# A change to a kernel

A Trainium2 kernel in raw Bass. Each change is traced through the code before it is run; then its result is given, and at the end why.

## The inputs

From the reference program:

~~~python
D_MODEL = 1024
BATCH = 1
SEQ = 1024
DEPTH = 2
GRID_W = 64
CTX_LEN = 256
HEAD_DIM = 64
ROPE_THETA = 10000.0
NORM_EPS = 1e-6
Q_BLOCK = 128
MIX_WIDTH = D_MODEL
A_HEADS = (MIX_WIDTH // 2) // (2 * HEAD_DIM)
A_QK = A_HEADS * 2 * HEAD_DIM
A_VDIM = 2 * HEAD_DIM
A_WIDTH = A_HEADS * A_VDIM
B_HEADS = (MIX_WIDTH // 2) // HEAD_DIM
B_WIDTH = B_HEADS * HEAD_DIM
NA_ROWS = 8
NA_COLS = 16
EVEN_IN = 2 * A_QK + A_WIDTH + 3 * B_WIDTH
C_HEADS = (MIX_WIDTH // 2) // HEAD_DIM
C_KV_HEADS = 2
C_REP = C_HEADS // C_KV_HEADS
C_Q = C_HEADS * HEAD_DIM
C_KV = C_KV_HEADS * HEAD_DIM
WINDOW = 128
D_HEADDIM = 64
D_INNER = MIX_WIDTH // 2
D_HEADS = D_INNER // D_HEADDIM
D_GROUPS = 2
D_HPG = D_HEADS // D_GROUPS
D_STATE = 128
D_CONV = 5
D_XBC = D_INNER + 2 * D_GROUPS * D_STATE
SSD_CHUNK = 128
ODD_IN = C_Q + 2 * C_KV + D_XBC + D_INNER + 2 * D_HEADS
N_EXPERTS = 16
EXPERT_FF = D_MODEL
CAPACITY_FACTOR = 2
~~~

The reference program's inputs, by name, type and shape:

~~~text
x: float32 [1, 1024, 1024]
c: float32 [1, 1024]
ctx: float32 [1, 256, 1024]
c_ctx: float32 [1024]
l0_w_mod: float32 [1024, 6144]
l0_b_mod: float32 [6144]
l0_g_pre_mix: float32 [1024]
l0_g_post_mix: float32 [1024]
l0_g_pre_ffn: float32 [1024]
l0_g_post_ffn: float32 [1024]
l0_w_in: float32 [1024, 3072]
l0_w_out: float32 [1024, 1024]
l0_lam_q1: float32 [64]
l0_lam_k1: float32 [64]
l0_lam_q2: float32 [64]
l0_lam_k2: float32 [64]
l0_subln_g: float32 [128]
l0_rpb: float32 [8, 15, 31]
l0_w_router: float32 [1024, 16]
l0_w_gate: float32 [16, 1024, 1024]
l0_w_up: float32 [16, 1024, 1024]
l0_w_down: float32 [16, 1024, 1024]
l1_w_mod: float32 [1024, 6144]
l1_b_mod: float32 [6144]
l1_g_pre_mix: float32 [1024]
l1_g_post_mix: float32 [1024]
l1_g_pre_ffn: float32 [1024]
l1_g_post_ffn: float32 [1024]
l1_w_in: float32 [1024, 2320]
l1_w_out: float32 [1024, 1024]
l1_sinks: float32 [8]
l1_conv_w: float32 [5, 1, 1024]
l1_conv_b: float32 [1024]
l1_a_log_f: float32 [8]
l1_a_log_b: float32 [8]
l1_dt_bias_f: float32 [8]
l1_dt_bias_b: float32 [8]
l1_d_skip: float32 [8]
l1_gnorm_g: float32 [512]
l1_w_router: float32 [1024, 16]
l1_w_gate: float32 [16, 1024, 1024]
l1_w_up: float32 [16, 1024, 1024]
l1_w_down: float32 [16, 1024, 1024]
~~~

## The kernel

This version passes the check below. Parts that the changes do not touch are left out, as marked.

~~~python
from contextlib import ExitStack
import math
import concourse.bass as bass
from concourse import mybir
F32 = mybir.dt.float32
I32 = mybir.dt.int32
U32 = mybir.dt.uint32
ALU = mybir.AluOpType
ACT = mybir.ActivationFunctionType
AX = mybir.AxisListType
P = 128
BANK = 512
D = 1024
KD = D // P
SEQ, CTX = 1024, 256
NTX, NTC = SEQ // P, CTX // P
# ... lines 17 to 22 left out
HD = 64
START = 1
SCALE = HD ** -0.5
class Signals:
# ... lines 27 to 29 left out
    def new(self):
        self.count += 1
        return self.stack.enter_context(self.nc.semaphore(f"signal{self.count}"))
# ... lines 33 to 47 left out
class Stage:
# ... lines 49 to 53 left out
    def sb(self, name, shape, dt=F32):
        return self.stack.enter_context(self.nc.sbuf_tensor(f"{self.name}_{name}", shape, dt))
    def ps(self, name, shape, dt=F32):
        return self.stack.enter_context(self.nc.psum_tensor(f"{self.name}_{name}_ps", shape, dt))
    def sem(self, name):
        s = Stage.signals.take()
        self.sems.append(s)
        return s
    def renew(self, sp):
        Stage.signals.renew(sp)
    def pool_sem(self, K, name):
        return K.stack.enter_context(self.nc.semaphore(f"{self.name}_{name}"))
# ... lines 66 to 69 left out
class Ahead:
    def __init__(self, nc, K, name, side=None):
        self.nc, self.K, self.name, self.side, self.stack = nc, K, name, side, ExitStack()
    def __enter__(self):
        return self
    def sb(self, name, shape, dt=F32):
        return self.stack.enter_context(self.nc.sbuf_tensor(f"{self.name}_{name}", shape, dt, side=self.side))
    def sem(self, name):
        return Stage.signals.take()
# ... lines 79 to 83 left out
        self.eng, self.sem, self.before, self.base, self.n = eng, sem, 0, 0, 0
# ... lines 85 to 89 left out
        self.before, self.n, self.per = self.before + self.n, 0, per
# ... lines 91 to 109 left out
class FirstLoads(Ahead):
    SLOTS = 4
# ... lines 112 to 139 left out
class RestOfModulation:
    SLOTS = 4
    def __init__(self, nc, st, K, rest, accs, name="mod", places=None, w_in=None):
# ... lines 143 to 148 left out
        self.bias = st.sb(name + "_bias", [P, len(rest), BANK])
# ... lines 150 to 158 left out
        for a, (_, b_mod, _) in enumerate(self.rest):
# ... lines 160 to 171 left out
    def add_bias(self, dve, a, j):
# ... lines 173 to 175 left out
        self.nc.vector.tensor_tensor(self.rows[strip(j), a, :], self.accs[a % len(self.accs)][strip(j), :], self.bias[strip(j), a, :], ALU.add).then_inc(self.added, 1)
# ... lines 177 to 197 left out
class AttentionAhead(Ahead):
    PREP = [(which, list(range(j, min(j + 4, NT)))) for which in range(2) for j in range(0, NT, 4)]
    def __init__(self, nc, K, proj, rope, subln_g, lam_vectors):
        super().__init__(nc, K, "attn_a_ahead", side="right")
        sb, sem = self.sb, self.sem
# ... lines 203 to 207 left out
        self.rope_in, self.const_in, self.rope_done, self.t_done, self.t_out, self.dve_step, self.pool_step = (sem(n) for n in (
# ... lines 209 to 211 left out
    def load_constants(self, eng):
# ... lines 213 to 215 left out
        for j, vec in enumerate(self.lam_vectors):
            eng.dma_start(self.lv[:, j, :], vec.rearrange("(a n) -> a n", a=1).broadcast_to([P, HD])).then_inc(self.const_in, 16)
# ... lines 218 to 230 left out
    def turn(self, pe, T, at):
        which, tiles = self.PREP[at]
        rotated, raw = ((self.qr, self.q), (self.kr, self.k))[which]
        pe.wait_ge(self.rope_done, START + 2)
        if at >= 2:
            pe.wait_ge(self.t_out, START + at - 1)
# ... lines 237 to 239 left out
    def turned(self, act, T, at):
        which, tiles = self.PREP[at]
        act.wait_ge(self.t_done, START + at + 1)
        to = (self.qT, self.kT)[which][0][:, tiles[0] * P:(tiles[-1] + 1) * P]
        self.nc.scalar.activation(to, T[at % 2][:, 0:len(tiles), :].rearrange("p a b -> p (a b)"), ACT.Copy,
                                  scale=SCALE if which == 0 else 1.0).then_inc(self.t_out, 1)
def project(nc, K, begun, following, res, mod, w_in, proj, window_bias):
    ROUNDS = w_in.shape[1] // BANK
    SLOTS, ORDER, PAIRS = FirstLoads.SLOTS, FirstLoads.ORDER, FirstLoads.HALF
# ... lines 249 to 253 left out
    with Stage(nc, "proj0") as st:
# ... lines 255 to 263 left out
        gate, bias, cond_rows = K.gate, ob[:, 1, 0], ob[:, 1, 1]
# ... lines 265 to 267 left out
        T = tp[0]
# ... lines 269 to 276 left out
        copied = st.pool_sem(K, "copied")
# ... lines 278 to 286 left out
        with nc.Block() as block:
# ... lines 288 to 307 left out
            def _(pool):
# ... lines 309 to 313 left out
                for first, source in ((0, begun.sources[0]), (SEQ, begun.sources[1])):
                    pool.dma_start(res[first:first + source.shape[0], :], source).then_inc(copied, 16)
# ... lines 316 to 318 left out
                pool.wait_ge(copied, 32)
            @block.scalar
            def _(act):
                def evacuate(i):
                    cond = ORDER[i] // NTX
                    act.wait_ge(tp_done, START + i + 1)
                    for k in range(HALF, KD):
                        a = nc.scalar.activation(hT[:, k, ORDER[i] * P:(ORDER[i] + 1) * P], tp[i % 2][1][:, k - HALF, :], ACT.Identity,
                                                 bias=shift[:, cond, k:k + 1], scale=gain[:, cond, k:k + 1])
                    a.then_inc(ha_done, 1)
                def normed(i):
                    s = i % SLOTS
                    act.wait_ge(xt_in[s], START + 16 * (i // SLOTS + 1))
                    nc.scalar.activation(sq[:], xt[:, s], ACT.Square, scale=D ** -0.5, accum_out=ms[:, i:i + 1]).then_inc(ms_done, 1)
# ... lines 333 to 338 left out
                    nc.scalar.activation(xn[:, i % 2], xt[:, s], ACT.Copy, scale=ms[:, i:i + 1]).then_inc(xn_done, 1)
                def keep(b):
                    act.wait_ge(mm_done, START + b * STEPS + 1)
                    after(act, dve_out, 3 * b)
                    nc.scalar.activation(kept[:, 0], X[b % 2][:, left], ACT.Copy).then_inc(act_out, 1)
                    act.wait_ge(mm_done, START + b * STEPS + 2)
                    nc.scalar.activation(kept[:, 1], Z[:, left], ACT.Copy).then_inc(act_out, 1)
                    act.wait_ge(mm_done, START + b * STEPS + 3)
                    nc.scalar.activation(kept[:, 2], X[b % 2][:, left], ACT.Copy).then_inc(act_out, 1)
                def last_quarter(b):
# ... lines 349 to 352 left out
                    nc.scalar.activation(ob[:, b % 2, 1, left], X[b % 2][:, left], ACT.Copy).then_inc(act_out, 1)
# ... lines 354 to 358 left out
                for j in range(GROUPS):
                    act.dma_start(bias[strip(j), :], begun.b_mod[j * BANK:(j + 1) * BANK].rearrange("(a n) -> a n", a=1).broadcast_to([2, BANK])).then_inc(bias_in, 16)
# ... lines 361 to 474 left out
            def _(dve):
# ... lines 476 to 519 left out
                nc.vector.memset(bias, 0.0).then_inc(cleared, 1)
# ... lines 521 to 528 left out
                nc.vector.tensor_tensor(cond_rows, acc[:], bias, ALU.add).then_inc(cond_rows_done, 1)
# ... lines 530 to 557 left out
class Constants:
    def __init__(self, nc, stack):
        self.stack = stack
        self.ident = stack.enter_context(nc.sbuf_tensor("ident", [P, P], F32))
        self.neg_half = stack.enter_context(nc.sbuf_tensor("neg_half", [P, 16], F32))
        self.gate = stack.enter_context(nc.sbuf_tensor("cond_gate", [P, 2, KD], F32))
        self.eps = stack.enter_context(nc.sbuf_tensor("eps", [P, 16], F32))
        with Stage(nc, "const") as st:
            filled = st.sem("filled")
            with nc.Block() as block:
                @block.gpsimd
                def _(pool):
                    nc.gpsimd.memset(self.neg_half[:], -0.5).then_inc(filled, 1)
                    nc.gpsimd.memset(self.eps[:], EPS).then_inc(filled, 1)
                    nc.gpsimd.memset(self.ident[:], 0.0).then_inc(filled, 1)
# ... lines 573 to 576 left out
def rotate_pairs(eng, link, src, dst, cos, sin, t1, t2):
    pair = src[:, 0:NTX, :].rearrange("p t (n two) -> p t n two", two=2)
# ... lines 579 to 585 left out
def differential_attention(nc, K, first, following, proj, layer_idx, out, rest):
    H = 4
    V0 = 2 * BANK
    LAM_INIT = 0.8 - 0.6 * math.exp(-0.3 * layer_idx)
    ITEMS = H * NT
    AHEAD = 3
    SLOTS = 3
# ... lines 593 to 597 left out
    def rounds(t):
        first, n = (0, NT) if t < NTX else (NTX, NTC)
        return [list(range(j, min(j + 4, first + n))) for j in range(first, first + n, 4)]
    PREP = first.PREP
# ... lines 602 to 604 left out
    chunk_at, turn_at = [0], [len(PREP)]
# ... lines 606 to 608 left out
    with Stage(nc, "attn_a") as st:
# ... lines 610 to 617 left out
        aT = st.sb("aT", [P, NT, P])
# ... lines 619 to 624 left out
        nmx = st.sb("nmx", [P, SLOTS, 2])
# ... lines 626 to 628 left out
        S = [[st.ps(f"s{s}{m}", [P, BANK]) for m in range(2)] for s in range(2)]
        T = [st.ps(f"t{s}", [P, 4, P]) for s in range(2)]
        O = st.ps("o", [P, BANK])
        const_in, rope_done, t_done, t_out, q_in, k_in = first.const_in, first.rope_done, first.t_done, first.t_out, first.q_in, first.k_in
        (s_done, r_done, c_done, a_done, o_done, o_out, lam_sum, lam_exp, dve_step, pool_step) = (st.sem(n) for n in (
            "s_done r_done c_done a_done o_done o_out lam_sum lam_exp dve_step pool_step").split())
        v_in = [st.sem(f"v_in{s}") for s in range(2)]
        copied = [st.sem(f"copied{m}") for m in range(2)]
# ... lines 637 to 641 left out
        with nc.Block() as block:
            @block.sync
            def _(sp):
                def load_qk(h):
                    if h >= 2:
                        sp.wait_ge(t_done, START + turn_at[(h - 2) * NT + len(PREP) + 1])
                    first.load_qk(sp, h)
                def load_v(h):
                    if h >= 2:
                        sp.wait_ge(o_done, START + (h - 1) * NT)
# ... lines 652 to 666 left out
            def _(pool):
                link = Link(pool, pool_step)
                def rotate(h, sources):
                    s = h % 2
                    for src, dst, loaded in sources:
                        pool.wait_ge(loaded[s], START + 16 * (h // 2 + 1))
                        pool.wait_ge(t_done, START + turn_at[(h - 1) * NT] if h >= 2 else START + len(PREP))
                        rotate_pairs(nc.gpsimd, link, src[s], dst, cos, sin, t1, t2)
                        pool.sem_inc(rope_done, 1)
                def normalise(h, first=0, end=NT):
                    s, n = h % 2, end - first
                    part = ob[:, s, first:end]
                    pool.wait_ge(o_out, START + h * NT + end)
# ... lines 680 to 697 left out
            def _(act):
                act.wait_ge(lam_sum, START + 1)
                nc.scalar.activation(ls[:], ls[:], ACT.Exp).then_inc(lam_exp, 1)
                def prep_out(h, which, tiles, at):
# ... lines 702 to 704 left out
                    nc.scalar.activation(to, T[at % 2][:, 0:len(tiles), :].rearrange("p a b -> p (a b)"), ACT.Copy,
                                         scale=SCALE if which == 0 else 1.0).then_inc(t_out, 1)
                def exp(n, m):
                    s, w = n % SLOTS, keys(n % NT)[1]
                    act.wait_ge(copied[m], START + chunk_at[n + 1])
                    if n >= SLOTS:
                        act.wait_ge(c_done, START + n - SLOTS + 1)
                    nc.scalar.activation(e[:, s, m, 0:w], e[:, s, m, 0:w], ACT.Exp, bias=nmx[:, s, m:m + 1], scale=-1.0,
                                         accum_out=sums[:, s, m:m + 1]).then_inc(exp_done[m], 1)
                def transposed(n, j):
                    tiles, at = rounds(n % NT)[j], turn_at[n] + j
                    act.wait_ge(t_done, START + at + 1)
                    nc.scalar.activation(aT[:, tiles[0]:tiles[-1] + 1, :], T[at % 2][:, 0:len(tiles), :], ACT.Copy).then_inc(t_out, 1)
                def output(n):
                    h, t = divmod(n, NT)
                    act.wait_ge(o_done, START + n + 1)
# ... lines 721 to 724 left out
                    nc.scalar.activation(sq[:, n % 2], O[:, 0:P], ACT.Square, scale=r[:, n % 4, 0:1],
                                         accum_out=ms[:, h % 2, t:t + 1]).then_inc(o_out, 1)
# ... lines 727 to 751 left out
            def _(dve):
# ... lines 753 to 759 left out
                def copy(n, j, m):
# ... lines 761 to 763 left out
                    if j >= 1:
                        dve.wait_ge(copied[m], START + i)
                    elif n >= SLOTS:
                        dve.wait_ge(a_done, START + n - SLOTS + 1)
                    nc.vector.tensor_scalar(e[:, s, m, c:c + w], S[i % 2][m][:, 0:w], -1.0, nmx[:, s, m:m + 1] if j else None,
                                            ALU.mult, ALU.min, accum_out=nmx[:, s, m:m + 1]).then_inc(copied[m], 1)
                def reciprocals(n):
                    for m in range(2):
                        dve.wait_ge(exp_done[m], START + n + 1)
                    if n >= 4:
                        dve.wait_ge(o_out, START + n - 3)
# ... lines 775 to 779 left out
                def combine(n):
# ... lines 781 to 783 left out
                    if n >= 2:
                        dve.wait_ge(t_done, START + turn_at[n - 2] + len(rounds((n - 2) % NT)))
# ... lines 786 to 814 left out
            def _(pe):
                def prepare(h, which, tiles, at):
# ... lines 817 to 823 left out
                    pe.wait_ge(t_out, START + at - 1)
# ... lines 825 to 827 left out
                def score(n, j):
                    h, t = divmod(n, NT)
                    i, first, (c, w) = chunk_at[n] + j, keys(t)[0], chunks(t)[j]
                    if j == 0:
                        pe.wait_ge(t_out, START + (turn_at[(h - 1) * NT + len(PREP) + 1] if h else len(PREP)))
                    if i >= 2:
                        for m in range(2):
                            pe.wait_ge(copied[m], START + i - 1)
# ... lines 836 to 839 left out
                def turn_round(n, j):
# ... lines 841 to 843 left out
                    pe.wait_ge(t_out, START + at - 1)
# ... lines 845 to 848 left out
                def weigh_values(n, j):
# ... lines 850 to 852 left out
                    pe.wait_ge(t_out, START + turn_at[n] + j + 1)
                    if j == 0 and n >= 1:
                        pe.wait_ge(o_out, START + n)
                    last = rounds(t)[-1][-1]
                    for kt in rounds(t)[j]:
                        mm = nc.tensor.matmul(O[:, 0:P], aT[:, kt, :], v[:, h % 2, kt, :], start=(kt * P == keys(t)[0]), stop=(kt == last))
                    if kt == last:
                        mm.then_inc(o_done, 1)
# ... lines 861 to 884 left out
class WindowBias:
# ... lines 886 to 894 left out
    def spread(self, sp):
# ... lines 896 to 898 left out
        for h in range(8):
            last = 1 if h == 7 else 0
            sp.dma_start(table[:, h * 15 * LINE:(h + 1) * 15 * LINE + last], zeros[:, 0:15 * LINE + last]).then_inc(self.cleared, 16)
# ... lines 902 to 941 left out
class BandAhead(Ahead):
# ... lines 943 to 947 left out
    def load_qk(self, sp):
        for h2 in range(2):
            sp.dma_start(self.q[:, 0:NTX, h2 * HD:(h2 + 1) * HD], self.rows[:, 0:NTX, h2 * 4 * HD:(h2 * 4 + 1) * HD]).then_inc(self.q_in, 16)
        sp.dma_start(self.k[:], self.rows[:, :, BANK:BANK + P]).then_inc(self.k_in, 16)
class MixAhead(Ahead):
# ... lines 953 to 961 left out
    def load_chunk(self, eng, k, to, done):
        if k in self.from_rows or self.from_turned[0]:
            eng.dma_start(to[:], self.w_out[k * P:(k + 1) * P, :]).then_inc(done, 16)
        else:
            for m in range(2):
                first = (m * 4 + k) * HD
                eng.dma_start(to[m * HD:(m + 1) * HD, :], self.w_out[first:first + HD, :]).then_inc(done, 16)
# ... lines 969 to 971 left out
def local_attention(nc, K, kind, proj, lines=None, sinks=None, first=None, following=None):
    near = kind == "near"
    PAIRS = 4
    NL = 5 if near else 3
    W = NL * P + CTX
    NQ = NT if near else NTX
    ITEMS = PAIRS * NQ
    AHEAD = 3
    SLOTS = 4
    CLASSES = 5 if near else 3
    HEADS = 2 if near else 1
# ... lines 983 to 988 stand in the diff
        if t >= NTX:
            return 0
        return {0: 0, 1: 1, 6: 3, 7: 4}.get(t, 2) if near else {0: 0, 7: 2}.get(t, 1)
    def span(t):
# ... lines 993 to 998 stand in the diff
        ctx = max(c, NL * P)
        return local + ([(ctx, SEQ + ctx - NL * P, c + w - ctx)] if c + w > ctx else [])
# ... lines 1001 to 1008 stand in the diff
    PREP = Q_PREP + K_PREP if near else Q_PREP
    FIRST = [] if near else Q_PREP + K_PREP
    def tile(n):
        return (n + NTX) % NQ if near else n % NQ
    def prep_of(n):
        i, t = divmod(n, NQ)
        return [PREP[t - 1]] if i + 1 < PAIRS and 1 <= t <= len(PREP) else []
    chunk_at, turn_at = [0], [len(FIRST)]
    for n in range(ITEMS):
        chunk_at.append(chunk_at[n] + len(chunks(tile(n))))
        turn_at.append(turn_at[n] + len(rounds(tile(n))) + len(prep_of(n)))
    def prepared(i):
        return turn_at[(i - 1) * NQ + len(PREP) + 1] if i else len(FIRST)
    def turned_by(engine, at):
        return (at + 1 - engine) // 2
    with Stage(nc, "attn_" + kind) as st:
        v = st.sb("v", [P, BUFS, NT, P])
        if near:
            q, k = [first.q, st.sb("q", [P, NT, P])], [first.k, st.sb("k", [P, NT, P])]
            qT, kT = [first.qT, st.sb("qT", [P, ROWS])], [first.kT, st.sb("kT", [P, ROWS])]
        else:
            q, k = [first.q, st.sb("q1", [P, NT, P])], [first.k]
# ... lines 1031 to 1052 stand in the diff
        rows = proj.rearrange("(t p) n -> p t n", p=P)
        if near:
            bias_in = [[st.sem(f"bias_in{s}{cls}") for cls in range(CLASSES)] for s in range(2)]
            PARTS = [(h2, cls, a) for h2 in range(2) for cls in range(CLASSES) for a in range(2)]
        else:
            sunk = st.sem("sunk")
            sink = st.sb("sink", [P, 2, PAIRS])
            nsink = st.sb("nsink", [P, 2, PAIRS])
# ... lines 1061 to 1065 left out
        def outside(eng, link, engine, s):
            for cls in range(CLASSES):
                for a in range(2):
                    at = bias_rows(cls, a)[0]
                    for x, y in ((0, at * GRID), ((at + 8) * GRID, NL * P)):
                        if y > x:
                            link(engine.memset(bias[a * GRID:(a + 1) * GRID, s, :, cls, x:y], NEG))
        def bias_parts(eng, i, parts):
            s = i % 2
            for h2, cls, a in parts:
                at, rel = bias_rows(cls, a)
                first = (i * 2 * 15 + h2 * 15 + rel) * GRID
                eng.dma_start(bias[a * GRID:(a + 1) * GRID, s, h2, cls, at * GRID:(at + 8) * GRID],
                              lines[:, first:first + 8 * GRID]).then_inc(bias_in[s][cls], 16)
        with nc.Block() as block:
            @block.sync
            def _(sp):
                def load_qk(i):
                    s = i % 2
                    if i >= (3 if near else 2):
                        sp.wait_ge(t_done, START + prepared(i - 2))
                    if near:
                        sp.dma_start(q[s][:], rows[:, :, Q0 + i * P:Q0 + (i + 1) * P]).then_inc(q_in[s], 16)
                        sp.dma_start(k[s][:], rows[:, :, K0 + i * P:K0 + (i + 1) * P]).then_inc(k_in[s], 16)
                    else:
                        for h2 in range(2):
                            at = Q0 + (h2 * PAIRS + i) * HD
                            sp.dma_start(q[s][:, 0:NQ, h2 * HD:(h2 + 1) * HD], rows[:, 0:NQ, at:at + HD]).then_inc(q_in[s], 16)
                def load_bias(i):
                    if i >= 2:
                        for m in range(2):
                            sp.wait_ge(copied[m], START + chunk_at[(i - 1) * NQ])
                    bias_parts(sp, i, PARTS if i else PARTS[:len(PARTS) // 2])
                def load_v(i):
                    if i >= 2:
                        sp.wait_ge(o_done, START + (i - 1) * NQ)
# ... lines 1102 to 1122 left out
            def _(pool):
                link = Link(pool, pool_step)
                if near:
                    for s in range(2):
                        link(nc.gpsimd.memset(bias[:, s, :, :, NL * P:W], 0.0))
# ... lines 1128 to 1130 left out
                else:
                    link(nc.gpsimd.memset(bias[:], 0.0))
                    def after_query(cls, c):
                        link(nc.gpsimd.affine_select(out=bias[:, 0, 0, cls, c * P:(c + 1) * P], in_=bias[:, 0, 0, cls, c * P:(c + 1) * P],
                                                     compare_op=ALU.is_ge, fill=NEG, base=0, pattern=[[-1, P]], channel_multiplier=1))
                    def before_query(cls, c):
                        link(nc.gpsimd.affine_select(out=bias[:, 0, 0, cls, c * P:(c + 1) * P], in_=bias[:, 0, 0, cls, c * P:(c + 1) * P],
                                                     compare_op=ALU.is_ge, fill=NEG, base=0, pattern=[[1, P]], channel_multiplier=-1))
                    after_query(0, 1)
                    link(nc.gpsimd.memset(bias[:, 0, 0, 0, 2 * P:3 * P], NEG))
                    before_query(1, 0)
                    after_query(1, 2)
                    link(nc.gpsimd.memset(bias[:, 0, 0, 2, 0:P], NEG))
# ... lines 1144 to 1152 left out
                    for n in range(ITEMS):
                        sink_column(n)
            def copy_turned(eng, at, to, tiles, scale):
                here = T[at % 3][:, 0:tiles, :].rearrange("p a b -> p (a b)")
                if at % 2 == 0:
                    eng.wait_ge(t_done, START + at + 1)
                    nc.scalar.activation(to, here, ACT.Copy, scale=scale).then_inc(t_out[0], 1)
                else:
                    eng.wait_ge(t_done, START + at + 1)
                    nc.vector.tensor_scalar(to, here, scale, None, ALU.mult).then_inc(t_out[1], 1)
            def prep_out(eng, i, which, tiles, at):
                to = (qT[i % 2], kT[i % BUFS])[which][:, tiles[0] * P:(tiles[-1] + 1) * P]
                copy_turned(eng, at, to, len(tiles), SCALE if which == 0 else 1.0)
# ... lines 1166 to 1171 stand in the diff
                def exp(n, m):
                    s, (first, end) = n % SLOTS, span(tile(n))
                    act.wait_ge(copied[m], START + chunk_at[n + 1])
                    if n >= SLOTS:
                        act.wait_ge(r_done, START + n - SLOTS + 1)
                    if not near:
                        act.wait_ge(sunk, START + n + 1)
# ... lines 1179 to 1189 stand in the diff
                    if at % 2 == 0:
                        prep_out(act, 0, which, tiles, at)
                for n in range(AHEAD - 1):
                    exp(n, 0)
                    exp(n, 1)
# ... lines 1195 to 1202 stand in the diff
                            turned(act, n, j)
                    if waiting:
                        exp(ahead, waiting.pop(0))
                    if 3 in mine:
                        turned(act, n, 3)
                    for m in waiting:
                        exp(ahead, m)
                    for which, tiles in prep_of(n):
# ... lines 1211 to 1217 stand in the diff
                def scores(n, j, m):
                    s, (c, w) = n % SLOTS, chunks(tile(n))[j]
                    i, pair = chunk_at[n] + j, n // NQ
                    dve.wait_ge(s_done, START + i + 1)
                    if n % NQ == 0 and j == 0 and m == 0 and pair < (2 if near else PAIRS):
                        dve.wait_ge(ready, START + (1, 3)[pair] if near else START + 1)
                    if near and tile(n) in (0, 1, 2, 6, 7) and j == 0 and m == 0:
                        dve.wait_ge(bias_in[pair % 2][bias_class(tile(n))], START + 16 * 4 * (pair // 2 + 1))
                    if j >= 1:
                        dve.wait_ge(copied[m], START + i)
                        first = nmx[:, s, m:m + 1]
                    else:
# ... lines 1230 to 1238 stand in the diff
                    if n >= 4:
                        dve.wait_ge(o_out, START + n - 3)
                    nc.vector.reciprocal(r[:, n % 4, :], sums[:, n % SLOTS, :]).then_inc(r_done, 1)
                    dve.wait_ge(r_done, START + n + 1)
# ... lines 1243 to 1250 stand in the diff
                for n in range(AHEAD):
                    if near and n == NTC:
                        outside(dve, link, nc.vector, 0)
                    for j in range(len(chunks(tile(n)))):
                        scores(n, j, 0)
                        scores(n, j, 1)
                reciprocals(0)
                for n in range(ITEMS):
                    ahead = n + AHEAD
                    todo = list(range(len(chunks(tile(ahead))))) if ahead < ITEMS else []
                    mine = [j for j in range(len(rounds(tile(n)))) if (turn_at[n] + j) % 2 == 1]
# ... lines 1262 to 1271 left out
                    if n + 1 < ITEMS:
# ... lines 1273 to 1276 left out
                    for which, tiles in prep_of(n):
                        at = turn_at[n + 1] - 1
                        if at % 2 == 1:
                            prep_out(dve, n // NQ + 1, which, tiles, at)
                output(ITEMS - 1)
            @block.tensor
            def _(pe):
                def slot_free(at):
                    if at >= 3:
                        pe.wait_ge(t_out[(at - 3) % 2], START + (at - 3) // 2 + 1)
                def prepare(i, which, tiles, at):
                    if which == 0:
                        pe.wait_ge(q_in[i % 2], START + (16 * ((i + 1) // 2) if near else 32 * (i // 2 + 1)))
                        src = q[i % 2]
                    else:
                        pe.wait_ge(k_in[i % BUFS], START + (16 * ((i + 1) // 2) if near else 16))
                        src = k[i % BUFS]
                    slot_free(at)
                    for j, t in enumerate(tiles):
                        mm = nc.tensor.transpose(T[at % 3][:, j, :], src[:, t, :], K.ident[:])
                    mm.then_inc(t_done, 1)
                def score(n, j):
                    i, t = n // NQ, tile(n)
                    at, (c, w) = chunk_at[n] + j, chunks(t)[j]
                    if n % NQ == 0 and j == 0:
                        for s in range(2):
                            after(pe, t_out[s], turned_by(s, prepared(i)))
                    if at >= 2:
                        for m in range(2):
                            pe.wait_ge(copied[m], START + at - 1)
                    for to, first, width in runs(t, c, w):
                        for m in range(2):
                            mm = nc.tensor.matmul(S[at % 2][m][:, to - c:to - c + width], qT[i % 2][m * HD:(m + 1) * HD, t * P:(t + 1) * P],
                                                  kT[i % BUFS][m * HD:(m + 1) * HD, first:first + width], start=True, stop=True)
                    mm.then_inc(s_done, 1)
                def turn_round(n, j):
                    at = turn_at[n] + j
                    if j == 0:
# ... lines 1315 to 1338 stand in the diff
                    for j in range(len(chunks(tile(n)))):
                        score(n, j)
                for n in range(ITEMS):
                    ahead = n + AHEAD
                    todo = list(range(len(chunks(tile(ahead))))) if ahead < ITEMS else []
                    turns = len(rounds(tile(n)))
                    for j in range(min(turns, 3)):
                        turn_round(n, j)
                    for j in todo:
# ... lines 1348 to 1354 stand in the diff
                        weigh_values(n, j)
def mix_out(nc, name, K, first, tiles, mixed, mod, g_post, g_pre, res, normed, moe, listed, down=None):
    HALF = KD // 2
    ROWS0 = first.from_rows[0] * P
    STEPS = 7
    PAIRS = tiles // 2
    SEQUENCE = [t for p in range(NTX // 2) for t in (p, p + NTX // 2)] + list(range(NTX, tiles))
    ORDER = list(first.from_turned) + list(first.from_rows)
    left, right = slice(0, BANK), slice(BANK, D)
    with Stage(nc, name) as st:
# ... lines 1365 to 1387 left out
        nmx = st.sb("nmx", [P, 1])
# ... lines 1389 to 1393 left out
        TO = st.ps("to", [P, HALF, P])
        TX = [st.ps(f"tx{h}", [P, 4, P]) for h in range(2)]
        X = [st.ps(f"x{s}", [P, BANK]) for s in range(2)]
        Z, W = st.ps("z", [P, BANK]), st.ps("w", [P, BANK])
        L = st.ps("l", [P, BANK])
        (wr_in, late_in, vec_in, vec_done, to_done, o_out, mm_done, act_out, dve_out, cols_done, sums_done, ms1, rs1, r_done, x_done, ms2, rs2, xn_done, tx_done, hv, ha,
         strips_done, strips_out, l_done, mx_done, ex_done, aff_done, at_done, af_done, filled, zeros_in, dve_step, pool_step) = (st.sem(n) for n in (
             "wr_in late_in vec_in vec_done to_done o_out mm_done act_out dve_out cols_done sums_done ms1 rs1 r_done x_done ms2 rs2 xn_done tx_done hv ha "
# ... lines 1402 to 1408 left out
        def listed_at(n):
            group, tile = divmod(SEQUENCE[n], NTX // 2)
# ... lines 1411 to 1415 left out
        with nc.Block() as block:
# ... lines 1417 to 1471 left out
            def _(act):
                def keep(p, i, bank, step):
                    act.wait_ge(mm_done, START + STEPS * p + step + 1)
                    after(act, dve_out, 3 * p)
                    nc.scalar.activation(part[:, i], bank[:], ACT.Copy).then_inc(act_out, 1)
                def last_quarter(p):
# ... lines 1478 to 1482 left out
                    nc.scalar.activation(y[:, n % 4, left], X[p % 2][:], ACT.Copy).then_inc(act_out, 1)
                def square_y(n):
# ... lines 1485 to 1488 left out
                    nc.scalar.activation(sq[:], y[:, n % 4], ACT.Square, scale=D ** -0.5, accum_out=ms[:, n % 2, 0:1]).then_inc(ms1, 1)
                def square_x(n):
                    act.wait_ge(x_done, START + n + 1)
                    nc.scalar.activation(sq[:], xr[:, n % 2, :], ACT.Square, scale=D ** -0.5, accum_out=ms[:, n % 2, 1:2]).then_inc(ms2, 1)
                def scaled(n):
# ... lines 1494 to 1497 left out
                    nc.scalar.activation(xn[:, slot, :], xr[:, slot, :], ACT.Copy, scale=rs[:, slot, 1:2]).then_inc(xn_done, 1)
# ... lines 1499 to 1510 left out
                def exp(n):
                    act.wait_ge(mx_done, START + n + 1)
                    nc.scalar.activation(ex[:], L[:, 0:E], ACT.Exp, bias=nmx[:], accum_out=es[:]).then_inc(ex_done, 1)
                def copy_strips(n):
                    act.wait_ge(strips_done, START + n + 1)
                    after(act, l_done, n)
                    nc.scalar.activation(strips[:], TX[1][:, 0, :], ACT.Copy).then_inc(strips_out, 1)
# ... lines 1518 to 1557 left out
            def _(dve):
                link = Link(dve, dve_step)
                top, low = [w[k] for k in ORDER[:HALF]], [w[k] for k in ORDER[HALF:]]
                def turned_rows(n):
# ... lines 1562 to 1565 left out
                    dve.sem_inc(o_out, 1)
# ... lines 1567 to 1616 left out
                def largest(n):
                    dve.wait_ge(l_done, START + n + 1)
                    nc.vector.tensor_reduce(nmx[:], L[:, 0:E], AX.X, ALU.max, negate=True).then_inc(mx_done, 1)
# ... lines 1620 to 1690 left out
            def _(pe):
                def turn_rows(n):
                    pe.wait_ge(o_in[n % 2], START + 16 * (n // 2 + 1))
                    if n >= 1:
                        pe.wait_ge(o_out, START + n)
# ... lines 1696 to 1698 left out
                def step(p, i):
# ... lines 1700 to 1708 left out
                    elif i == 1:
                        if p == 0 and w_late:
                            pe.wait_ge(late_in, START + 16)
                        pe.wait_ge(o_out, START + 2 * p + 1)
# ... lines 1713 to 1766 left out
                def turn_affinity(n):
                    pe.wait_ge(aff_done, START + n + 1)
                    nc.tensor.transpose(L[0:E, P:2 * P], ex[:], K.ident[:]).then_inc(at_done, 1)
# ... lines 1770 to 1822 left out
        self.nc, self.K, self.with_ctx = nc, K, with_ctx
# ... lines 1824 to 1830 left out
        self.first = st.sb("first", [P, E])
# ... lines 1832 to 1863 left out
        first, second = self.lane(0), self.lane(1)
# ... lines 1865 to 1887 left out
class FrontAhead(Ahead):
    SLOTS = 3
# ... lines 1890 to 1937 left out
def experts(nc, name, K, with_ctx, listed, normed, mod, g_pre, w_gate, w_up, w_down, moe, following, out=None, down=None, last_third=None):
# ... lines 1939 to 1943 left out
    with Stage(nc, name) as st:
# ... lines 1945 to 1997 left out
        with nc.Block() as block:
# ... lines 1999 to 2121 left out
            def _(act):
# ... lines 2123 to 2139 left out
                def square(t):
                    act.wait_ge(m_in[t % M_SLOTS], START + 16 * (t // M_SLOTS + 1))
                    after(act, ms_done, t)
                    nc.scalar.activation(sq[:], m[:, t % M_SLOTS, :], ACT.Square, scale=D ** -0.5, accum_out=ms[:, t:t + 1]).then_inc(ms_done, 1)
                with act.Fori(0, E - 1 if ends else E) as e:
# ... lines 2145 to 2149 left out
                    nc.scalar.activation(y[:, 0:BANK], Y[0][:], ACT.Copy, scale=wt[:]).then_inc(ya, 1)
                    if with_ctx:
                        act.wait_ge(yc_done, START + e + 2)
                        nc.scalar.activation(yc[:], YC[:, 0:D // 4], ACT.Copy, scale=wtc[:]).then_inc(yc_out, 1)
                if down:
                    closing.store(act)
                if ends:
# ... lines 2157 to 2163 left out
                    for h in range(2):
                        act.wait_ge(row_done, START + h + 1)
                        nc.scalar.activation(sq[:, h * BANK:(h + 1) * BANK], y[:, h * BANK:(h + 1) * BANK], ACT.Square, scale=D ** -0.5,
                                             accum_out=last_ms[:, h:h + 1]).then_inc(row_ms, 1)
# ... lines 2168 to 2319 left out
class Kept:
    def __init__(self, nc, stack):
        def sb(name, shape):
            return stack.enter_context(nc.sbuf_tensor(f"kept_{name}", shape, F32))
# ... lines 2324 to 2329 left out
def front(nc, K, kept, first, res, proj, moe):
    SLOTS = FrontAhead.SLOTS
# ... lines 2332 to 2337 left out
    with Stage(nc, "front") as st:
# ... lines 2339 to 2358 left out
        T = [tp[0][0], tp[0][1], tp[1][0]]
# ... lines 2360 to 2373 left out
        with nc.Block() as block:
# ... lines 2375 to 2420 left out
            def _(act):
# ... lines 2422 to 2430 left out
                def evacuate(t):
                    act.wait_ge(tp_done, START + t + 1)
                    for k in range(4, KD):
                        a = nc.scalar.activation(hT[:, k, t * P:(t + 1) * P], tp[t % 2][1][:, k - 4, :], ACT.Identity,
                                                 bias=shift[:, t // NTX, k:k + 1], scale=gain[:, t // NTX, k:k + 1])
# ... lines 2436 to 2617 left out
def scan(nc, K, kept, w_in, proj, d_skip, gnorm_g, rope, out, following):
# ... lines 2619 to 2631 left out
    seen, ends = {}, {}
# ... lines 2633 to 2639 left out
    with Stage(nc, "scan") as st:
# ... lines 2641 to 2646 left out
        last = st.sb("last", [P, 2, H8])
# ... lines 2648 to 2668 left out
        ST, OF, YD, F = (st.ps(n, [P, BANK]) for n in ("st", "of", "yd", "f"))
# ... lines 2670 to 2677 left out
        w_sem, k_in, q_out, o_out = ([st.sem(f"{n}{s}") for s in range(2)] for n in ("w_in", "k_in", "q_out", "o_out"))
# ... lines 2679 to 2685 left out
        def rotate(eng, link, t, done):
            s = t % 2
            pair = qk[:, s, :].rearrange("p (h n two) -> p h n two", two=2, n=HD)
# ... lines 2689 to 2954 left out
        K = Constants(nc, stack)
# ... lines 2956 to 3019 left out
~~~

## The check

Each version is built for the chip and then run in the instruction-level simulator with its race detector on. The run must end, and the outputs must be finite and agree with the reference within bounds. A version can fail by a data race, a semaphore race, a deadlock, NaN or inf, wrong values, a read of memory that it has not written, or a refusal by the build. The simulator fills memory that was never written with NaN and refuses most reads of bytes that still belong to an earlier tile.

## Change 1, to the kernel above

~~~diff
--- before.py
+++ after.py
@@ -983,6 +983,7 @@
     BUFS = 2 if near else 1
     Q0, K0, V0 = (NEAR_Q, NEAR_Q + BANK, NEAR_Q + 2 * BANK) if near else (0, 512, 640)
     BIG = 3.0e38
+    FACTOR = None
     def start(t):
         return min(max(t - NL // 2, 0), NTX - NL)
     def bias_class(t):
@@ -993,6 +994,8 @@
         return (0, W) if t < NTX else (NL * P, W)
     def chunks(t):
         first, end = span(t)
+        if not near:
+            return [(0, NL * P), (NL * P, CTX)]
         return [(c, min(BANK, end - c)) for c in range(first, end, BANK)]
     def runs(t, c, w):
         local = [(c, start(t) * P + c, min(c + w, NL * P) - c)] if c < NL * P else []
@@ -1001,8 +1004,10 @@
     def rounds(t):
         seen = [(c * P, start(t) + c) for c in range(NL)] if t < NTX else []
         seen += [(NL * P + c * P, NTX + c) for c in range(NTC)]
-        every = [(m, c, vt, n == 0, n == len(seen) - 1) for n, (c, vt) in enumerate(seen) for m in range(2)]
+        every = [(m, c, vt, n == 0, n == len(seen) - 1) for n, (c, vt) in enumerate(seen) for m in range(2)] + [FACTOR]
         return [every[j:j + 4] for j in range(0, len(every), 4)]
+    def factor_of(n):
+        return len([entry for group in rounds(tile(n)) for entry in group]) - 1
     MOST = 2 * (NL + NTC)
     Q_PREP = [(0, list(range(j, min(j + 4, NQ)))) for j in range(0, NQ, 4)]
     K_PREP = [(1, list(range(j, min(j + 4, NT)))) for j in range(0, NT, 4)]
@@ -1031,22 +1036,20 @@
             qT, kT = [st.sb(f"qT{s}", [P, NQ * P]) for s in range(2)], [st.sb("kT", [P, ROWS])]
         bias = st.sb("bias", [P, BUFS, HEADS, CLASSES, W])
         e = st.sb("e", [P, SLOTS, 2, W + 1])
-        aT = st.sb("aT", [P, MOST, P])
+        aT = st.sb("aT", [P, MOST + 1, P])
         turned_out = following.turned
-        rT = st.sb("rT", [P, 2, P])
         nmx = st.sb("nmx", [P, SLOTS, 2])
         sums = st.sb("sums", [P, SLOTS, 2])
         r = st.sb("r", [P, 4, 2])
         rw = st.sb("rw", [P, 4, 2, HD])
         S = [[st.ps(f"s{s}{m}", [P, BANK]) for m in range(2)] for s in range(2)]
         T = [st.ps(f"tr{s}", [P, 4, P]) for s in range(3)]
-        O = st.ps("o", [P, 2, 2, P])
+        O = st.ps("o", [P, 2, P])
         (ready, s_done, r_done, rw_done, t_done, o_done, o_out, pool_step, dve_step, const_in) = (st.sem(n) for n in (
             "ready s_done r_done rw_done t_done o_done o_out pool_step dve_step const_in").split())
         q_in, k_in, v_in = ([st.sem(f"{n}{s}") for s in range(2)] for n in ("q_in", "k_in", "v_in"))
         if not near:
             q_in[0], k_in[0] = first.q_in, first.k_in
-        rT_done = st.sem("rT_done")
         copied = [st.sem(f"copied{m}") for m in range(2)]
         exp_done = [st.sem(f"exp_done{m}") for m in range(2)]
         t_out = [st.sem(f"t_out{s}") for s in range(2)]
@@ -1166,6 +1169,8 @@
             def turned(eng, n, j):
                 seen = rounds(tile(n))[j]
                 to = aT[:, 4 * j:4 * j + len(seen), :].rearrange("p a b -> p (a b)")
+                if FACTOR in seen and n >= 1:
+                    eng.wait_ge(o_out, START + n)
                 copy_turned(eng, turn_at[n] + j, to, len(seen), 1.0)
             @block.scalar
             def _(act):
@@ -1179,11 +1184,6 @@
                         end = W + 1
                     nc.scalar.activation(e[:, s, m, first:end], e[:, s, m, first:end], ACT.Exp, bias=nmx[:, s, m:m + 1], scale=-1.0,
                                          accum_out=sums[:, s, m:m + 1]).then_inc(exp_done[m], 1)
-                def turned_factor(n):
-                    act.wait_ge(o_done, START + n + 1)
-                    if n >= 2:
-                        act.wait_ge(o_out, START + n - 1)
-                    nc.scalar.activation(rT[:, n % 2, :], O[:, n % 2, 1, :], ACT.Copy).then_inc(rT_done, 1)
                 if near:
                     bias_parts(act, 0, PARTS[len(PARTS) // 2:])
                 for at, (which, tiles) in enumerate(FIRST):
@@ -1195,8 +1195,6 @@
                 for n in range(ITEMS):
                     ahead = n + AHEAD - 1
                     waiting = [m for m in range(2) if ahead < ITEMS]
-                    if n >= 1:
-                        turned_factor(n - 1)
                     mine = [j for j in range(len(rounds(tile(n)))) if (turn_at[n] + j) % 2 == 0]
                     for j in mine:
                         if j < 3:
@@ -1211,7 +1209,6 @@
                         at = turn_at[n + 1] - 1
                         if at % 2 == 0:
                             prep_out(act, n // NQ + 1, which, tiles, at)
-                turned_factor(ITEMS - 1)
             @block.vector
             def _(dve):
                 link = Link(dve, dve_step)
@@ -1230,9 +1227,13 @@
                         first = BIG if near else nsink[:, m, pair:pair + 1]
                         if n >= SLOTS:
                             dve.wait_ge(t_done, START + turn_at[n - SLOTS] + len(rounds(tile(n - SLOTS))))
-                    nc.vector.tensor_tensor_reduce(e[:, s, m, c:c + w], S[i % 2][m][:, 0:w],
-                                                   bias[:, pair % BUFS, m % HEADS, bias_class(tile(n)), c:c + w], -1.0, first,
-                                                   ALU.add, ALU.min, nmx[:, s, m:m + 1]).then_inc(copied[m], 1)
+                    if c and not near:
+                        nc.vector.tensor_scalar(e[:, s, m, c:c + w], S[i % 2][m][:, 0:w], -1.0, first, ALU.mult, ALU.min,
+                                                accum_out=nmx[:, s, m:m + 1]).then_inc(copied[m], 1)
+                    else:
+                        nc.vector.tensor_tensor_reduce(e[:, s, m, c:c + w], S[i % 2][m][:, 0:w],
+                                                       bias[:, pair % BUFS, m % HEADS, bias_class(tile(n)), c:c + w], -1.0, first,
+                                                       ALU.add, ALU.min, nmx[:, s, m:m + 1]).then_inc(copied[m], 1)
                 def reciprocals(n):
                     for m in range(2):
                         dve.wait_ge(exp_done[m], START + n + 1)
@@ -1243,8 +1244,10 @@
                     nc.vector.tensor_copy(rw[:, n % 4], r[:, n % 4, :].unsqueeze(2).to_broadcast([P, 2, HD])).then_inc(rw_done, 1)
                 def output(n):
                     i, t = n // NQ, tile(n)
-                    dve.wait_ge(rT_done, START + n + 1)
-                    nc.vector.tensor_tensor(turned_out[:, i, t * P:(t + 1) * P], O[:, n % 2, 0, :], rT[:, n % 2, :], ALU.mult).then_inc(o_out, 1)
+                    at = turn_at[n] + len(rounds(t)) - 1
+                    dve.wait_ge(o_done, START + n + 1)
+                    dve.wait_ge(t_out[at % 2], START + at // 2 + 1)
+                    nc.vector.tensor_tensor(turned_out[:, i, t * P:(t + 1) * P], O[:, n % 2, :], aT[:, factor_of(n), :], ALU.mult).then_inc(o_out, 1)
                 for at, (which, tiles) in enumerate(FIRST):
                     if at % 2 == 1:
                         prep_out(dve, 0, which, tiles, at)
@@ -1315,24 +1318,28 @@
                         for m in range(2):
                             pe.wait_ge(exp_done[m], START + n + 1)
                     slot_free(at)
-                    for b, (m, c, _, _, _) in enumerate(rounds(tile(n))[j]):
-                        mm = nc.tensor.transpose(T[at % 3][:, b, :], e[:, n % SLOTS, m, c:c + P], K.ident[:])
+                    for b, entry in enumerate(rounds(tile(n))[j]):
+                        if entry is FACTOR:
+                            pe.wait_ge(rw_done, START + n + 1)
+                            mm = nc.tensor.transpose(T[at % 3][:, b, :], rw[:, n % 4].rearrange("p m c -> p (m c)"), K.ident[:])
+                        else:
+                            m, c = entry[:2]
+                            mm = nc.tensor.transpose(T[at % 3][:, b, :], e[:, n % SLOTS, m, c:c + P], K.ident[:])
                     mm.then_inc(t_done, 1)
                 def weigh_values(n, j):
                     i, at = n // NQ, turn_at[n] + j
                     if n % NQ == 0 and j == 0:
                         pe.wait_ge(v_in[i % BUFS], START + 16 * (i // 2 + 1 if near else 1))
+                    if n >= 1 and j == 0:
+                        pe.wait_ge(o_out, START + n)
                     pe.wait_ge(t_out[at % 2], START + at // 2 + 1)
-                    for b, (m, _, vt, first, last) in enumerate(rounds(tile(n))[j]):
-                        mm = nc.tensor.matmul(O[m * HD:(m + 1) * HD, n % 2, 0, :], v[:, i % BUFS, vt, m * HD:(m + 1) * HD], aT[:, 4 * j + b, :],
-                                         start=first, stop=last)
-                    if j == len(rounds(tile(n))) - 1:
-                        mm.then_inc(o_done, 1)
-                def turn_factor(n):
-                    pe.wait_ge(rw_done, START + n + 1)
-                    if n >= 1:
-                        pe.wait_ge(o_out, START + n)
-                    nc.tensor.transpose(O[:, n % 2, 1, :], rw[:, n % 4].rearrange("p m c -> p (m c)"), K.ident[:])
+                    for b, entry in enumerate(rounds(tile(n))[j]):
+                        if entry is not FACTOR:
+                            m, _, vt, first, last = entry
+                            mm = nc.tensor.matmul(O[m * HD:(m + 1) * HD, n % 2, :], v[:, i % BUFS, vt, m * HD:(m + 1) * HD], aT[:, 4 * j + b, :],
+                                                  start=first, stop=last)
+                            if last and m:
+                                mm.then_inc(o_done, 1)
                 for at, (which, tiles) in enumerate(FIRST):
                     prepare(0, which, tiles, at)
                 for n in range(AHEAD):
@@ -1348,7 +1355,6 @@
                         score(ahead, j)
                     for j in range(3, turns):
                         turn_round(n, j)
-                    turn_factor(n)
                     for which, tiles in prep_of(n):
                         prepare(n // NQ + 1, which, tiles, turn_at[n + 1] - 1)
                     for j in range(turns):
~~~

### Trace

1. Hunks in order.
 - `FACTOR = None`: a marker entry, no buffer.
 - `chunks`: when not near, the split becomes (0,384),(384,256).
 - `rounds`: one `FACTOR` entry is appended; `factor_of(n)` gives its index.
 - Buffers: `aT` grows to MOST+1 blocks; `rT` goes; `O` shrinks to [P,2,P]; semaphore `rT_done` goes.
 - `turned`: a round holding `FACTOR` waits `o_out`.
 - ACT: `turned_factor` and its two call sites go.
 - `scores`: the context chunk, not near, uses `tensor_scalar` on `e`, `S`, `nmx`.
 - `output`: waits `o_done` and `t_out`, and multiplies `O` by `aT[:, factor_of(n), :]`.
 - PE: `turn_round` transposes `rw` into `T`; `weigh_values` gains the `o_out` wait and moves the `o_done` increment; `turn_factor` goes.

2. `chunks`, not near: NL=3, W=640. Chunk 0 gives `runs` only the local part, since ctx=max(0,384)=384 and 0+384 is not above 384. Chunk 1 has c=384, no local part, and a context run (384, 1024, 256). Widths 384 and 256 fit a 512-float bank. The chunk count stays two, so the `chunk_at` values do not move.

3. Does the `tensor_scalar` form lose the bias or clamp `e`? The context columns of `bias` are zero: `memset(bias[:], 0.0)` and then selects and memsets only inside columns 0:384. `differential_attention` uses the same call with `nmx` as second scalar and min accumulated, and with None at j=0; that shows min is the reduction and the second scalar its start, so `e` is -S and `nmx` carries on. One PSUM input and one pointer scalar on the Vector engine is legal. `dve.wait_ge(copied[m], START + i)` orders the read of `nmx`. Closed.

4. Shapes of `rounds`. Near, t<8: 7 pairs, 14 entries plus 1 = 15, rounds 4,4,4,3, factor index 14, and `aT` has 15 blocks. Near, context tiles: 2 pairs, 4 plus 1 = 5, rounds 4 and 1, factor index 4. Not near: 11 entries, rounds 4,4,3, index 10 of 11 blocks. All indices are in range. `aT` grows by one block as `rT` frees two.

5. `O` and accumulation. m=0 writes partitions 0-63 and m=1 writes 64-127. The Trainium skill's PSUM page states that a first matmul clears the bits of its bank in the quadrants it writes; only one group is open per quadrant here. Does PE write the `O` bank while DVE reads the other half for n-1? `if n >= 1 and j == 0: pe.wait_ge(o_out, START + n)` waits for output(n-1). The collision is closed by that line. The last entry of m=1 precedes `FACTOR`, and matmuls complete in order, so `o_done` covers the item.

6. `rw`: PE waits `rw_done` START+n+1 before its transpose. `reciprocals(n)` overwrites slot n%4 after `o_out` START+n-3, that is after output(n-4), which waited the `t_out` of that factor round, which needed PE's transpose. Closed.

7. `output(n)`: at = turn_at[n]+len(rounds)-1 is the factor round; `t_out[at % 2]` reaching START+at//2+1 is its copy, on either engine. So the factor in `aT` is written before the read.

8. Who overwrites that block after the read? `aT` has a single copy. Formerly its readers were only PE matmuls, and `t_done` of a later transpose covers those, since matmuls complete in program order. Now DVE also reads it in output(n-1). The guard is `if FACTOR in seen and n >= 1: eng.wait_ge(o_out, START + n)`. Is the block holding item n-1's factor always written in item n by the round that holds item n's factor? With equal tile kinds it is: index 14 after 14, 4 after 4, 10 after 10.

9. Mixed kinds, near: tile(n)=(n+8)%10, so n=0,1 are context tiles 8,9 and n=2 is tile 0. Item 1 keeps its factor in block 4. Item 2 round j=1 has entries 4..7 and writes `aT[:, 4:8]`; `FACTOR` is in j=3. So turned(2,1) overwrites block 4 without the `o_out` wait.

10. Which engine runs turned(2,1)? Near has FIRST=[], turn_at[0]=0. Item 0: 2 rounds, `prep_of(0)` empty as t=0, so turn_at[1]=2. Item 1: 2 rounds and one prep round, so turn_at[2]=5. Round j=1 of item 2 is at=6, even: ACT writes it. The read is DVE's output(1), on another queue.

11. Is there an indirect order from output(1) to that ACT write? ACT waits `t_done` START+7. PE reaches it after turn_round(2,0) and turn_round(2,1), whose waits are `exp_done` START+3, slot_free(5) (the copy at=2) and slot_free(6) (the copy at=3, item 1's factor write by DVE). Neither is output(1). PE's `o_out` START+2 wait stands in weigh_values(2,0), which follows all turn rounds of item 2. weigh_values(1,0) waited only START+1, which is output(0). Earlier score(4) waits on `copied` of earlier chunks; the prepare round of item 1 waits a load and at-3.

12. On ACT's own queue, before turned(2,1): turned(1,0) at=2, the exps of item 3, prep_out at=4. None waits output(1); exp(3) has n below SLOTS. So ACT's write to block 4 is ordered after the factor write and after PE's weighing of item 1, but not after DVE's read. The race is real: output(1) starts on `o_done` START+2 while PE goes straight on to turn item 2.

13. Opposite change, n=9 (tile 7, index 14) to n=10 (context): item 10 writes blocks 0..4 only, so block 14 is safe. Items 11 to 12 repeat the step 9 pattern, with parity deciding the engine.

14. Deadlock question: if DVE ran an own factor round of item n before output(n-1), its wait could never be met. The order inside DVE's loop is in lines left out; it cannot be settled. For ACT-run factor rounds, output(n-1) needs only item n-1's weighing and copies, so no cycle shows.

15. Weighing: chunks, shapes, PSUM bank sharing and `rw` hold. The one printed fault is step 9 to 12: ACT's copy into `aT[:, 4:8]` against DVE's read of `aT[:, 4, :]`, with no wait joining them, on item 2 of the first pair. It does not depend on the hidden DVE order. The forecast is a data race.

Verdict before the run: it fails with a data race (chance of passing: 8 in 100).

### Result

The version failed with a data race.

~~~text
RaceCondition: Single-core race (core 0)
WRITE(attn_near_aT) without proper synchronization with prior op READ(attn_near_aT) which is DVE instruction #583, but this WRITE is only synchronized with DVE instructions through #572.
Prior Instruction I-6929 : DVE TensorTensor wait:S[signal108]>=3 out=[dt.float32@mix0_ahead_turned_set+1152:[[5120, 128], [1, 128]]] in=[dt.float32@attn_near_o_ps_set+128:[[256, 128], [1, 128]], dt.float32@attn_near_aT_set+512:[[1920, 128], [1, 128]]] op=AluOpType.mult  update:S[signal93]++1
Current Instruction I-6456 : ACT Activation wait:S[signal91]>=8 out=[dt.float32@attn_near_aT_set+512:[[1920, 128], [1, 512]]] in=[dt.float32@attn_near_tr0_ps_set:[[512, 128], [1, 512]], 0, 1, 0] func=ActivationFunctionType.Copy  update:S[signal107]++1
~~~

## Trying a fix

Steps 9 to 12 found it: the READ's `signal108>=3` is `output(1)` and the WRITE's `signal91>=8` is ACT's `turned(2, 1)`; both begin at aT+512, block 4. The round overwriting item n-1's factor must wait for `o_out`; item n's factor round keeps its wait.

~~~diff
--- before.py
+++ after.py
@@ -1170,5 +1170,5 @@
                 seen = rounds(tile(n))[j]
                 to = aT[:, 4 * j:4 * j + len(seen), :].rearrange("p a b -> p (a b)")
-                if FACTOR in seen and n >= 1:
+                if n >= 1 and (FACTOR in seen or factor_of(n - 1) // 4 == j):
                     eng.wait_ge(o_out, START + n)
                 copy_turned(eng, turn_at[n] + j, to, len(seen), 1.0)
~~~

Items 2, 12, 22 and 32 now wait for `output(n - 1)` before block 4 is overwritten; the wait at block 14 stays. The first three waits stand on ACT, whose earlier work suffices for that output. Item 32's round 131 is on DVE, where a later `output(31)` would deadlock. The failing run got past round 3, DVE's factor copy with the same kind of wait, so `output(n - 1)` likely comes first. Faults later in the run may still be hidden. Chance of passing: 85 in 100.

The patched version passed the check.

The pass confirms that the widened condition closes the race and that the added waits, item 32's on DVE included, bring no deadlock; the patched version was not run on a chip. It cures the fault: the overwriting round now waits for the last reader. It gives up the overlap of ACT's round 6 with `output(1)`, and likewise that of ACT's rounds 48 and 90 with `output(11)` and `output(21)`. The try's guess about item 32 rested on the DVE loop's left-out lines; only the pass settles it. The `FACTOR in seen` half was there before. No other printed place needs mending.

## Why change 1 failed

The rule comes from the code and the message: an overwrite must be ordered after the last reader. In the passing kernel the factor sat in `rT`, and only PE read `aT`, so `t_done` of a later transpose covered its readers. A chip is exposed too: the Trainium skill's overview calls unsynchronised concurrent access a real hazard. No version was run on a chip, so wrong values there are not shown.

The trace in hindsight. The forecast was right. Steps 9 to 12 decided it, and the message names exactly their pair. Step 14 rested on the DVE loop's left-out lines. The patched version keeps every wait of the failing one, adds more and completes, so the failing version's waits close no cycle either. Step 3 says the context columns of `bias` stay zero, though part of the setup there is left out; the patched version keeps that code and passes.

To carry over. When a buffer gains a reader on another engine, order each overwrite after every reader of the bytes that it takes, by a wait of its own or by one that already orders it. Where the block's place varies from item to item, find the write that takes the old bytes, which need not be the one that writes the new value, and trace it by hand where the block count changes.
